# A change to a kernel

A Trainium2 kernel in raw Bass. Each change is traced through the code before it is run; then its result is given, and at the end why.

## The inputs

From the reference program:

~~~python
D_MODEL = 2048
BATCH = 1
SEQ = 256
DEPTH = 1
HEAD_DIM = 64
NSA_HEADS = 16
NSA_KV_HEADS = 2
NSA_HPG = NSA_HEADS // NSA_KV_HEADS
CMP_LEN = 32
CMP_STRIDE = 16
CMP_HIDDEN = 128
SLC_BLOCK = 64
N_SELECT = 16
NSA_WINDOW = 512
FORCE_BONUS = 1e4
SWA_HEADS = 16
SWA_KV_HEADS = 2
SWA_HPG = SWA_HEADS // SWA_KV_HEADS
SWA_WINDOW = 128
REL_BUCKETS = 32
REL_EXACT = 16
REL_MAX_DIST = 2048
PEER_HEADS = 8
PEER_NKEYS = 128
PEER_EXPERTS = PEER_NKEYS * PEER_NKEYS
PEER_QDIM = 256
PEER_TOPK = 16
PEER_CHUNK = 128
Q_BLOCK = 128
NEG = -1e30
RMS_EPS = 1e-6
NSA_Q_W = NSA_HEADS * HEAD_DIM
NSA_KV_W = NSA_KV_HEADS * HEAD_DIM
NSA_GATE_W = NSA_HEADS * 3
SWA_Q_W = SWA_HEADS * HEAD_DIM
SWA_KV_W = SWA_KV_HEADS * HEAD_DIM
MIX_WIDTH = NSA_Q_W + SWA_Q_W
PROJ_SPLITS = (NSA_Q_W, NSA_KV_W, NSA_KV_W, NSA_KV_W, NSA_KV_W, NSA_KV_W, NSA_KV_W, NSA_GATE_W, SWA_Q_W, SWA_KV_W, SWA_KV_W)
PROJ_WIDTH = sum(PROJ_SPLITS)
SLC_OFFSETS = (-1, 0, 1, 2, 3)
MIX_WIDTH_2 = D_MODEL
EPS = 1e-6
def setup_inputs(seed=0):
    out = dict(first_inputs(seed))
    for name, value in second_inputs(seed + 1).items():
        if name != "x":
            out[name + "_2"] = value
    return out
def setup_inputs(seed=0):
    import zlib
    import numpy as np
    out = dict(_drawn_inputs(seed))
    spreads = {}
    factors = {'attn_norm': 5.153,
     'cmp_pos_k': 8.0,
     'sinks': 4.802,
     'ffn_norm': 6.681,
     'norm1_w_2': 2.882,
     'q_norm_w_2': 8.0,
     'k_norm_w_2': 8.0,
     'ssm_conv_b_2': 3.158,
     'ssm_norm_w_2': 4.712,
     'norm2_w_2': 4.253,
     'ffn_conv_b_2': 4.591,
     'd_skip_2': 29.767}
    for name, (base, spread) in spreads.items():
        noise = np.random.default_rng([zlib.crc32(name.encode()), seed]).standard_normal(out[name].shape)
        drawn = base * np.exp(spread * noise) if base else spread * noise
        out[name] = jnp.asarray(drawn.astype(out[name].dtype))
    for name, factor in factors.items():
        out[name] = (out[name] * factor).astype(out[name].dtype)
    return out
~~~

## The kernel

This version passes the check below. Parts that the changes do not touch are left out, as marked.

~~~python
import math
from contextlib import ExitStack
import numpy as np
import concourse.bass as bass
from concourse import mybir
P = 128
T = 256
TT = T // P
D = 2048
KT = D // P
TILE = 2048
RAW = 2
HALF = TILE // 2
SPLIT = 4
LOOKAHEAD = 3
QUAD = 8
N = 512
# ... lines 18 to 20 left out
HEADS = 16
DH = 64
GROUP_HEADS = 8
CMP_LEN, CMP_STRIDE, CMP_HIDDEN = 32, 16, 128
# ... lines 25 to 32 left out
PEER_HEADS, PEER_KEYS, TOPK = 8, 128, 16
# ... lines 34 to 46 left out
FF_GROUPS = 22
EXPERT_QUADS = EXPERT_TILES // 4
CHOICE_QUADS = 12
PICK_ROWS = 4
GATE_QUADS = 16
UNITS = 3 * HEADS
SET = 4
NSA_UNITS = 2 * HEADS
# ... lines 55 to 61 stand in the diff
U32 = mybir.dt.uint32
ALU = mybir.AluOpType
ACT = mybir.ActivationFunctionType
AX = mybir.AxisListType
def build(nc, ins, out):
    ctx = ExitStack()
    with ctx:
        def sb(name, shape, dt=F32):
            return ctx.enter_context(nc.sbuf_tensor(name, shape, dt))
        def sem(name):
            return ctx.enter_context(nc.semaphore(name))
# ... lines 73 to 77 left out
        act_both = sb("act_both", [P, KT, 2, T], F32R)
        act_high, act_low = act_both[:, :, 0, :], act_both[:, :, 1, :]
# ... lines 80 to 85 left out
        bank = ctx.enter_context(nc.psum_tensor("bank", [P, 8, N], F32))
# ... lines 87 to 92 left out
        token_scale = sb("token_scale", [P, T])
# ... lines 94 to 119 left out
        q1 = r1.take(16 * T, "p (c t) -> p c t", c=16)
# ... lines 121 to 149 left out
        bias_swa = r1_cmp.take(HEADS * T, "p (h y) -> p h y", y=T)
# ... lines 151 to 170 left out
        part = r2.take(2 * TT * PEER_HEADS * TOPK, "p (s r) -> p s r", s=2)
# ... lines 172 to 213 left out
        logits2, probs_t2, _, negmax2, expsum2 = attention_buffers(r4)
# ... lines 215 to 271 left out
        swa_bias_landed = [sem(f"swa_bias_landed{n}") for n in range(2)]
# ... lines 273 to 280 left out
        half_used = [sem(f"half_used{b}") for b in range(SPLIT)]
        pair_copied = [sem(f"pair_copied{b}") for b in range(2)]
# ... lines 283 to 316 left out
        picked_turned = sem("picked_turned")
        picked_copied = sem("picked_copied")
        first_ready = [sem(f"first_ready{c}") for c in range(SLOTS)]
        onehots_ready = [sem(f"onehots_ready{c}") for c in range(SLOTS)]
        first_high_ready = [sem(f"first_high_ready{c}") for c in range(SLOTS)]
# ... lines 322 to 327 stand in the diff
        gelu_done = sem("gelu_done")
        hidden_stored = [sem(f"hidden_stored{b}") for b in range(2)]
        mix_landed = [sem(f"mix_landed{b}") for b in range(2)]
        weighed_ready = sem("weighed_ready")
        weighed_high_ready = sem("weighed_high_ready")
# ... lines 333 to 372 left out
        PRIMED = 1
# ... lines 374 to 383 left out
        def half(name, p, quad=0):
            q, p = quad + (quads[name] + p // QUAD), p % QUAD
            return p % SPLIT, p // 2 % RAW, p % 2, 2 * q + p // 4
# ... lines 387 to 390 left out
        def pair(name, g):
            return (groups[name] + g) % 2, (groups[name] + g) // 2
        DOWN_TILES = FF_TILES // 4
        DOWN_HALVES = 2 * DOWN_TILES
        DOWN_USES = [6, 6, 5, 5]
        DOWN_LOADS = [6, 5]
        def up_results(j, first):
            if first:
                b, _ = pair("w_up_2_t", j)
                return bank[:, 2 * b:2 * b + 2, :].rearrange("p b (q t) -> p (b q) t", t=T)
            return bank[:, 4 * j:4 * j + 4, 0:T]
        def wait_pairs(eng, name):
            n = next(n for which, _, n in STREAM if which == name)
            for g in (n - 2, n - 1):
                b, used = pair(name, g)
                eng.wait_ge(pair_copied[b], 2 * (used + 1) + PRIMED)
        def row(ap, n):
            return ap.unsqueeze(len(ap.shape)).to_broadcast([*ap.shape, n])
        def copies(ap, n, at=1):
            shape = list(ap.shape)
            return ap.unsqueeze(at).to_broadcast([*shape[:at], n, *shape[at:]])
        class Steps:
# ... lines 413 to 419 left out
            def link(self, instruction):
                self.note(instruction)
                self.settle()
        units1 = []
        for n in range(UNITS):
            double, j, g = n // (2 * SET), n % (2 * SET) // 2, n % 2
            swa = double >= NSA_UNITS // (2 * SET)
            part_no, branch = (double - 4, 2) if swa else (double // 2, double % 2)
            c, part_of = SET * part_no + j, slice(DH * g, DH * g + DH)
# ... lines 429 to 439 stand in the diff
                  for h in range(HEADS2)]
        FRONT = 24
        SCAN_PE = {name: n + 1 for n, name in enumerate(["x 0", "x 1", "products", "sums 0", "out 0", "sums 1", "out 1", "carried"])}
        SCAN_DVE = {name: n + 1 for n, name in enumerate(
            ["x 0", "x 1", "triangle 0", "products", "decay 0", "triangle 1", "rest", "out 0", "decay 1", "state", "out 1"])}
        best_found = []
        block = ctx.enter_context(nc.Block())
        @block.sync
        def _(sp):
# ... lines 449 to 512 left out
            for g in range(4):
                b, used = pair(name, g)
                sp.wait_ge(pair_copied[b], 2 * (used + 1) + PRIMED)
# ... lines 516 to 519 left out
        def _(pe):
            prime(pe, [*half_used, *gates_done])
            def mm(out_, lhs_t, rhs, start=True, stop=True):
                return pe.matmul(out_, lhs_t, rhs, start=start, stop=stop, skip_group_check=True)
# ... lines 524 to 529 left out
            def take(h):
                b, _, _, used = h
                pe.wait_ge(low_ready[b], used + 1 + PRIMED)
                return [ap[:, :].rearrange("p (k n) -> p k n", k=2) for ap in (high[b], low[b])]
            def take_flat(h):
                b, _, _, used = h
                pe.wait_ge(low_ready[b], used + 1 + PRIMED)
                return high[b], low[b]
            def product(b, halves, lhs, stationary_weights, between=lambda p: None, before=lambda p: None, k0=0, after=lambda k: None):
                every = slice(None)
                for p, h in enumerate(halves):
                    before(p)
                    w = take(h)
                    for k in range(2):
                        kt = k0 + 2 * p + k
                        first, last = p == 0 and k == 0, p == len(halves) - 1 and k == 1
                        if stationary_weights:
                            for n in range(stationary_weights):
                                m = mm3(bank[:, 2 * b + n // 2, T * (n % 2):T * (n % 2) + T],
                                        parts(w, every, k, slice(P * n, P * n + P)), parts(lhs, every, kt, every),
                                        start=first and n % 2 == 0, stop=last)
                        else:
                            for t in range(TT):
                                m = mm3(bank[:, 2 * b + t, :], parts(lhs, every, kt, slice(P * t, P * t + P)),
                                        parts(w, every, k, every), start=first, stop=last)
                        if k:
                            m.then_inc(half_used[h[0]], 1)
                        after(2 * p + k)
                    between(p)
            def product_group(name, g, i=0, stationary_weights=4, between=lambda p: None, before=lambda p: None):
                b, used = pair(name, g)
                pe.wait_ge(pair_copied[b], i * 2 + 2 * used + PRIMED)
                product(b, [half(name, p, i * 2 + g) for p in range(QUAD)], (act_high, act_low), stationary_weights, between, before)
            def wait_copied(name, g):
                b, used = pair(name, g)
                pe.wait_ge(pair_copied[b], 2 * (used + 1) + PRIMED)
# ... lines 566 to 571 left out
            def first_hooks(n, src):
# ... lines 573 to 575 left out
                def between(p):
                    if p < 2:
                        for b in (4 + 2 * p, 5 + 2 * p):
                            turn_block(n, src, b)
                return between, before
            def turn_block(n, src, b):
# ... lines 582 to 584 left out
                elif n in (2, 6) and i == 0:
                    wait_copied("w_out_t" if n == 2 else "w_out_2_t", 4 + quarter)
# ... lines 587 to 611 left out
            def scores2(n):
# ... lines 613 to 615 left out
                mm(bank[:, 4 + n % 2, T:T + P], u["q"][:, 0:P], u["k"][:, 0:P]).then_inc(scores_done, 1)
# ... lines 617 to 623 left out
            def mix2(n):
# ... lines 625 to 632 left out
                mm(bank[:, 7, at:at + DH2], pt[:, T:T + P], u["v"][0]).then_inc(mixed, 1)
# ... lines 634 to 665 left out
            def scan_step(step):
# ... lines 667 to 727 left out
                elif step in (66, 71):
                    g = step // 71
                    pe.wait_ge(ssm_scaled, 2 * g + 2)
                    pe.wait_ge(turned_parts, PARTS0[5] + 4)
                    for i in range(TT):
                        for j in range(4):
# ... lines 734 to 740 stand in the diff
                        m = mm(bank[:, 2 + u["g"], at:at + keys], u["q"][:, tokens], u["k"][:, 0:keys])
                    if n in CMP_SCORES_WITH and at == 0:
                        cmp_scores(CMP_SCORES_WITH[n])
                m.then_inc(scores_done, 2)
            def attention_turn(n):
# ... lines 746 to 758 left out
            def attention_mix(n):
# ... lines 760 to 764 left out
                for g in range(2):
                    mm(chunk_at(j, g, P), units1[n + g]["v"][1], probs_t1[:, g, T:T + P], start=fresh, stop=False)
                for g in range(2):
                    m = mm(chunk_at(j, g), units1[n + g]["v"][0], probs_t1[:, g, 0:T], start=False, stop=u["swa"])
                m.then_inc(mixed, 2)
                if u["branch"] == 1 and j >= 2:
                    pe.wait_ge(cmp_copied, u["part"] + 1)
                    for c in (2 * j - 4, 2 * j - 3):
                        for g in range(2):
                            m = mm(chunk_at(c, g), cmp_v[:, SET * g + c, :], cmp_probs_t[:, u["part"], :], start=False)
# ... lines 775 to 781 stand in the diff
                if slot - 6 in pair_at:
                    attention_turn(pair_at[slot - 6])
                if slot in pair_at:
                    attention_scores(pair_at[slot])
                if slot - 7 in pair_at:
                    attention_mix(pair_at[slot - 7])
            def cmp_scores(part):
                for i in range(TT):
                    for h in range(SET):
                        at = bank[:, 2 + i, 3 * P:N].rearrange("p (g h c) -> p g h c", g=2, c=CMP_PAD)[:, :, h, :]
                        mm(at, q1[:, SET * part + h, P * i:P * i + P], cmp_k[:, :, :])
            def compress(p):
# ... lines 794 to 807 left out
                elif p == 5:
# ... lines 809 to 812 left out
                    mm(bank[:, 5, 0:DH], cmp_hid8[:, :, :, :].rearrange("p g h c -> p (g h c)"), cmp_w2[:, 1, :]).then_inc(cmp_pe, 1)
            def out_group(g, after=lambda k: None, name="w_out_t", lhs=(act_high, act_low), k0=None, between=lambda p: None,
                          before=lambda p: None):
                b, used = pair(name, g)
                pe.wait_ge(pair_copied[b], 2 * used + PRIMED)
                product(b, [half(name, QUAD // 2 * g + p) for p in range(QUAD // 2)], lhs, 0,
                        k0=QUAD * (g // 4) if k0 is None else k0, after=after, between=between, before=before)
# ... lines 820 to 829 left out
            def distance_table():
                pe.wait_ge(tables_landed, 16 * len(TABLES))
                mm(bank[0:2 * HEADS, 2, 0:3 * P], buckets[0:BUCKETS + 2, 0:2 * HEADS], onehot_rev[0:BUCKETS + 2, :]).then_inc(tables_done, 1)
# ... lines 833 to 859 left out
            pe.wait_ge(pair_copied[b], 2 * used + PRIMED)
            pe.wait_ge(tables_copied, 2)
            every = slice(None)
            acts = (act_high, act_low)
            for p in range(QUAD):
                h = half("w_in_t", p, 1)
                w = take(h)
                for k in range(2):
                    kt, first, last = 2 * p + k, p == 0 and k == 0, p == QUAD - 1 and k == 1
                    mm3(bank[:, 4, 0:T], parts(w, every, k, slice(0, P)), parts(acts, every, kt, every), first, last)
                    for t in range(TT):
                        m = mm3(bank[:, 2 * b + t, 0:3 * P], parts(acts, every, kt, slice(P * t, P * t + P)),
                                parts(w, every, k, slice(P, N)), first, last)
# ... lines 873 to 893 stand in the diff
            for g in range(4, 8):
                out_group(g, between=lambda p: turn_column(2, PEER_SCALE, p, g - 5))
            def subkey_scores(g):
                b, used = pair("peer_wq_t", g)
                pe.wait_ge(subkeys_landed, 16)
                pe.wait_ge(pair_copied[b], 2 * (used + 1) + PRIMED)
# ... lines 900 to 906 left out
            for g in range(4):
                if g == 0:
                    product_group("peer_wq_t", g, 0, 4, lambda p: turn_column(2, PEER_SCALE, p, 3), wait_columns(2))
                else:
                    product_group("peer_wq_t", g, between=lambda p: subkey_scores(g - 1) if p == 0 else None)
            def expert_hidden(n, j):
                if j % 2 == 0 and not (isinstance(n, int) and n == 0):
                    pe.wait_ge(hidden_summed, 2 * n + (j // 2 - 1 + PRIMED))
                for p in (2 * j, 2 * j + 1):
                    h = half("experts_u_t", p, n)
                    w_high, w_low = take_flat(h)
                    for k in range(KT // 2):
                        kt, block = KT // 2 * (p % 2) + k, slice(P * k, P * k + P)
                        if isinstance(n, int) and n == 0 and j == 0 and k % 2 == 0:
                            pe.wait_ge(resplit_done, kt // 2 + 1)
                        mm(bank[:, j, :], w_high[:, block], act_both[:, kt, :, :].rearrange("p s t -> p (s t)"),
                           start=kt == 0, stop=False)
                    for k in range(KT // 2):
                        kt, block = KT // 2 * (p % 2) + k, slice(P * k, P * k + P)
                        m = mm(bank[:, j, T:], w_low[:, block], act_high[:, kt, :], start=False, stop=kt == KT - 1)
                    m.then_inc(half_used[h[0]], 1)
# ... lines 928 to 936 left out
            def expert_mix(n, j, start=False, stop=False):
                for p in (2 * j, 2 * j + 1):
# ... lines 939 to 952 left out
                    m.then_inc(half_used[h[0]], 1)
            wait_copied("peer_wq_t", 2)
            for j in range(4):
                if j == 2:
                    wait_copied("peer_wq_t", 3)
# ... lines 958 to 1000 left out
            for g in range(3, 11):
# ... lines 1002 to 1004 left out
                pe.wait_ge(pair_copied[b], 2 * used + PRIMED)
                product(b, [half("w_in_2_t", p, g) for p in range(QUAD)], acts, 0,
                        between=lambda p: scan_step(8 * (g - 3) + p),
                        after=lambda k: attention2_slot(KT * (g - 8) + k) if g >= 8 else None)
# ... lines 1009 to 1015 left out
            def up_product(j, i=0):
                b, used = pair("w_up_2_t", j)
                pe.wait_ge(pair_copied[b], i * 2 + 2 * used + PRIMED)
                for p in range(QUAD):
                    h = half("w_up_2_t", p, i * 2 + j)
                    w_high, w_low = take(h)
# ... lines 1022 to 1029 left out
                    m.then_inc(half_used[h[0]], 1)
# ... lines 1031 to 1035 left out
            def down_product(g, i=0, before=lambda p: None):
                b, used = pair("w_down_2_t", g)
                pe.wait_ge(pair_copied[b], i * 2 + 2 * used + PRIMED)
# ... lines 1039 to 1045 left out
        def _(dve):
            prime(dve, [*low_ready, *pair_copied, weighed_ready, *hidden_ready, hidden_summed])
            steps = Steps(dve, dve_step)
            link, note, settle = steps.link, steps.note, steps.settle
# ... lines 1050 to 1100 left out
            def split_o1(*pairs_):
                for n in pairs_:
                    two = slice(2 * n, 2 * n + 2)
                    dve.wait_ge(turned_high, PARTS0[1] + n + 1)
                    dve.tensor_tensor(act_low[:, two, :], o1[:, two, :], as_f32(act_high[:, two, :]), ALU.subtract).then_inc(turned_parts, 1)
            def group_done(name, g, i=0, between=lambda p: None):
                for p in range(QUAD):
                    split_low(half(name, p + LOOKAHEAD, i * 2 + g))
                    between(p)
                b, _, _, used = half(name, QUAD - 1, i * 2 + g)
                dve.wait_ge(half_used[b], used + 1 + PRIMED)
                return pair(name, g)[0]
# ... lines 1113 to 1151 left out
            def attention_logits(n):
# ... lines 1153 to 1156 left out
                if n in (0, NSA_UNITS // 2):
                    dve.wait_ge(bias_landed[2 * n // NSA_UNITS], 16 * BIAS_PIECES)
                if n in (NSA_UNITS, NSA_UNITS + 2 * SET):
                    dve.wait_ge(swa_bias_landed[(n - NSA_UNITS) // (2 * SET)], 16 * BIAS_PIECES)
# ... lines 1161 to 1166 left out
                last = dve.scalar_tensor_tensor(at[:, :, T + 1:T + 1 + P], scores_[:, :, T:T + P], DH ** -0.5,
# ... lines 1168 to 1186 left out
                    link(dve.tensor_tensor(sums, sums, gate1[:, :, heads, 1 + u["branch"]], ALU.mult))
# ... lines 1188 to 1197 left out
            def cmp_logits_done(part):
                settle()
                link(dve.tensor_reduce(cmp_stat[:, part, 0, :], cmp_rows(part), AX.X, ALU.max))
                dve.tensor_tensor(cmp_rows(part), cmp_rows(part), row(cmp_stat[:, part, 0, :], CMP_PAD), ALU.subtract).then_inc(cmp_shifted, 1)
            def cmp_probs_done(part):
                total, shares = cmp_stat[:, part, 1, :], cmp_stat[:, part, 2, :]
                dve.wait_ge(cmp_act, 3 + part)
# ... lines 1205 to 1211 left out
                dve.tensor_tensor(cmp_logits[:, part, :, :, :, :].rearrange("p i g h c -> p i (g h) c"),
                                  cmp_logits[:, part, :, :, :, :].rearrange("p i g h c -> p i (g h) c"),
                                  copies(valid_c, GROUP_HEADS, at=2), ALU.mult).then_inc(cmp_dve, 1)
            def attention_slot(slot):
                if slot in pair_at:
                    attention_logits(pair_at[slot])
                if slot % 16 == 5 and slot < 32:
                    cmp_logits_done(slot // 16)
                elif slot % 16 == 9 and slot < 32:
                    cmp_probs_done(slot // 16)
                if slot - 3 in pair_at:
                    scale_probs(pair_at[slot - 3])
            def cmp_heads(p):
                if p == 4:
                    dve.wait_ge(cmp_act, 2)
                    dve.tensor_copy(cmp_hid8, copies(cmp_hid[:, :, 1, :], SET, at=2)).then_inc(cmp_dve, 1)
                elif p == 7:
                    dve.wait_ge(cmp_pe, 3)
                    dve.tensor_tensor(cmp_v, copies(bank[:, 5, 0:DH], 2 * SET), row(block_of, DH), ALU.mult)
                    for g in range(2):
                        part_of = slice(DH * g, DH * g + DH)
                        m = dve.tensor_copy(cmp_k[part_of, g, :], bank[part_of, 4, 0:CMP_PAD])
                    m.then_inc(cmp_dve, 1)
            def x_gain(q):
                c, two = 4 * q, slice(4 * q, 4 * q + 4)
                dve.wait_ge(turned, TT * (q + 1))
                dve.tensor_tensor(act_whole[:, two, :].rearrange("p c (i t) -> p i c t", i=TT),
                                  bank[:, 4 + 2 * (q % 2):6 + 2 * (q % 2), :].rearrange("p i (c t) -> p i c t", c=4),
                                  copies(row(gains[:, 0, c:c + 4], P), TT), ALU.mult).then_inc(turned_read, TT)
            def x_low(q):
                two = slice(4 * q, 4 * q + 4)
                dve.wait_ge(turned_high, TT * (q + 1))
                dve.tensor_tensor(act_low[:, two, :], act_whole[:, two, :], as_f32(act_high[:, two, :]), ALU.subtract).then_inc(turned_parts, TT)
# ... lines 1245 to 1254 left out
            for q in range(1, X_QUARTERS):
# ... lines 1256 to 1259 left out
                if q == 1:
                    dve.wait_ge(tables_done, 1)
                    dve.tensor_copy(by_distance[0:2 * HEADS, :], bank[0:2 * HEADS, 2, 0:3 * P]).then_inc(tables_copied, 1)
# ... lines 1263 to 1276 left out
            hb, _, _, done = half("w_in_t", QUAD - 1)
            dve.wait_ge(half_used[hb], done + 1 + PRIMED)
# ... lines 1279 to 1281 left out
            for k in range(2):
                dve.tensor_tensor(k1[:, 2 * k:2 * k + 2, :], bank[:, 2 * b + k, :].rearrange("p (c t) -> p c t", c=2),
                                  copies(token_scale[:, :], 2), ALU.mult).then_inc(pair_copied[b], 1)
# ... lines 1285 to 1288 left out
            for t in range(TT):
                dve.tensor_scalar(v1[:, t, :], bank[:, 2 * b + t, 0:3 * P], stat[:, 2 + t:3 + t], None, ALU.mult).then_inc(pair_copied[b], 1)
            link(dve.tensor_tensor(k1[:, 4, :], bank[:, 4, 0:T], token_scale[:, :], ALU.mult))
            dve.wait_ge(stage1_landed, STAGE1_DMAS)
            for v in range(2):
                src = k1[:, 3 + v, :]
                blocks = bass.AP(tensor=src.tensor, offset=src.offset,
                                 ap=[list(src.ap[0]), [1, CMP_LEN], [CMP_STRIDE, N_CMP]])
                for g in range(2):
                    part_of = slice(DH * g, DH * g + DH)
# ... lines 1299 to 1335 stand in the diff
                b, used = pair("w_out_t", g)
                hb, _, _, done = half("w_out_t", QUAD // 2 * (g + 1) - 1)
                dve.wait_ge(half_used[hb], done + 1 + PRIMED)
# ... lines 1339 to 1346 stand in the diff
                for _ in range(n):
                    if given[0] % 4 == 3 and given[0] > 4:
                        sum_hidden(0, given[0] // 4 - 1)
                    split_low(half("experts_u_t", given[0]))
                    given[0] += 1
            def sum_hidden(n, j):
                at = hidden[:, j % 2, :].rearrange("p (e t) -> p e t", e=2)
                dve.wait_ge(hidden_first, 2 * n + (j + 1))
                dve.tensor_tensor(at, at, bank[:, 2 * (j % 2):2 * (j % 2) + 2, T:], ALU.add).then_inc(hidden_summed, 1)
# ... lines 1356 to 1380 left out
            def resplit_scale(p):
                b, _, _, used = half("peer_wq_t", p, 3)
                dve.wait_ge(half_used[b], used + 1 + PRIMED)
# ... lines 1384 to 1395 left out
            for g in range(4):
# ... lines 1397 to 1403 left out
                for k in range(2):
                    dve.tensor_copy(peer_q[:, 4 * g + 2 * k:4 * g + 2 * k + 2, :].rearrange("p c t -> p (c t)"),
                                    bank[:, 2 * b + k, :]).then_inc(pair_copied[b], 1)
# ... lines 1407 to 1486 left out
            def sum_gates(q, n, j):
# ... lines 1488 to 1490 left out
                dve.tensor_tensor(at, at, gate_parts(c)[:, 1], ALU.add).then_inc(gates_copied[c], 1)
# ... lines 1492 to 1513 left out
                    split_tile_low("experts_u_t", n + (CHOICE_QUADS + GATE_QUADS), j)
# ... lines 1515 to 1530 left out
            def add_mix(*ns):
                for n in ns:
                    t, q = MIX_ORDER[n]
                    b, _, _, used = half("experts_v_t", QUAD * EXPERT_QUADS - 2 + n // 4)
# ... lines 1535 to 1749 left out
            for g in range(11):
# ... lines 1751 to 1760 left out
                hb, _, _, done = half("w_in_2_t", QUAD - 1, g)
# ... lines 1762 to 1773 left out
                if g < 3:
                    dve.wait_ge(pair_copied[b], 2 * (used + 1) + PRIMED)
                if g == 0:
                    dve.wait_ge(narrow_split, 3)
                    dve.tensor_tensor(narrow_w[1][:, 0:KT * SSM_HEADS], dt_w.rearrange("p k n -> p (k n)"),
                                      as_f32(narrow_w[0][:, 0:KT * SSM_HEADS]), ALU.subtract).then_inc(narrow_split, 1)
            for g in range(8):
# ... lines 1781 to 1785 left out
                hb, _, _, done = half("w_out_2_t", QUAD // 2 * (g + 1) - 1)
                dve.wait_ge(half_used[hb], done + 1 + PRIMED)
                for t in range(TT):
                    part_ = resid[:, t, N * (g % 4):N * (g % 4) + N]
                    dve.tensor_tensor(part_, bank[:, 2 * b + t, :], part_, ALU.add).then_inc(pair_copied[b], 1)
            third_column(6, act_whole)
            def scale_up(i, j, first=False):
                b, used = pair("w_up_2_t", j)
                sb_, _, _, used_ = half("w_up_2_t", QUAD - 1, i * 2 + j)
                dve.wait_ge(half_used[sb_], used_ + 1 + PRIMED)
                summed = up_results(j, first)
                if not first:
                    dve.wait_ge(up_halves_copied[j], i + j)
                    dve.tensor_tensor(summed, summed, taps[:, j, :, :], ALU.add).then_inc(up_summed[j], 1)
                    dve.wait_ge(up_summed[j], i + j)
                dve.tensor_tensor(summed, summed, copies(token_scale[:, :], 4), ALU.mult).then_inc(up_scaled[j], 1)
            def conv_step_of(i, j, step, first=False):
# ... lines 1803 to 1805 left out
                if step in (0, 1):
# ... lines 1807 to 1811 left out
                    for q in range(4):
# ... lines 1813 to 1815 left out
                        m.then_inc(conv_step[j] if tap == 1 else conv_done[j] if q < 2 else pair_copied[b], 1)
                elif step == 2:
                    dve.wait_ge(silu_done[j], i + 1)
                    dve.wait_ge(pair_copied[b], 2 * i + 2 * (used + 1) + PRIMED)
# ... lines 1820 to 1825 left out
            def up_group(g, i=0, before=True, first=False):
                for p in range(QUAD):
# ... lines 1828 to 1832 left out
                    elif not before:
                        norm_step(6, 5, act_whole, p)
                        if p == QUAD - 2:
                            dve.wait_ge(scale_spread, UP_SCALE + 1)
                            dve.tensor_copy(token_scale[:, :], bank[:, 4, 0:T]).then_inc(up_scale_taken, 1)
# ... lines 1838 to 1847 left out
            def down_group(b, g, column, last=False):
# ... lines 1849 to 1853 left out
                sb_, _, _, used = down_half(DOWN_HALVES - 1, g)
                dve.wait_ge(half_used[sb_], used + 1 + PRIMED)
                for t in range(TT):
                    part_ = resid[:, t, column]
                    dve.tensor_tensor(part_, bank[:, 2 * b + t, :], part_, ALU.add).then_inc(pair_copied[b], 1)
# ... lines 1859 to 1861 left out
        def _(act):
# ... lines 1863 to 1866 left out
            def split_high(h):
                b, r, which, used = h
                act.wait_ge(raw_landed[r], 16 * used + 16)
                act.wait_ge(half_used[b], used + PRIMED)
                act.activation(high[b][:, :], raw[r][:, HALF * which:HALF * (which + 1)], ACT.Copy
                               ).then_inc(high_ready[b], 1)
            def load_bias(dst, first_head, part_no, piece):
                a = BIAS_COPIES * piece
                at = GROUP_HEADS * part_no
                return act.dma_start(dst[a:a + BIAS_COPIES, at:at + GROUP_HEADS], bass.AP(
                    tensor=bias_copies, offset=P - 1 - a + (first_head + at) * 3 * P,
                    ap=[[BIAS_ROW - 1, BIAS_COPIES], [3 * P, GROUP_HEADS], [1, T]]))
# ... lines 1879 to 1890 left out
            def exps2(n):
                act.wait_ge(logits_ready, 2 * (UNITS + n + 1))
                for at, width, col in ((0, T, UNITS + n), (T + 1, P, n)):
                    part_ = logits2[:, n % 2, at:at + width]
                    act.activation(part_, part_, ACT.Exp, bias=negmax2[:, col:col + 1],
                                   accum_out=expsum2[:, col:col + 1]).then_inc(probs_ready, 1)
            def copy_probs2(n):
                act.wait_ge(probs_turned, UNITS + n + 1)
                if n >= 2:
                    act.wait_ge(mixed, UNITS + n - 1)
# ... lines 1901 to 1908 left out
            def exps1(n):
                act.wait_ge(logits_ready, 2 * (n + 2))
                for u in units1[n:n + 2]:
                    s, at_ = 1 if u["swa"] else 0, logits1[:, (n + u["g"]) % LOGITS1, :]
                    for at, width, col in ((0, T + s, UNITS + u["col"]), (T + 1, P + s, u["col"])):
                        part_ = at_[:, at:at + width]
                        act.activation(part_, part_, ACT.Exp, bias=negmax1[:, col:col + 1],
                                       accum_out=expsum1[:, col:col + 1]).then_inc(probs_ready, 1)
# ... lines 1917 to 1922 left out
                act.activation(probs_t1[:, :, :], bank[:, 4:6, 0:3 * P], ACT.Copy).then_inc(probs_copied, 2)
            def copy_chunks(n):
                if n < 4:
                    act.wait_ge(chunks_done, n + 1)
# ... lines 1927 to 1933 stand in the diff
                if slot - 6 in pair_at:
                    copy_probs1(pair_at[slot - 6])
                if slot in pair_at:
                    exps1(pair_at[slot])
                if slot % 16 == 7 and slot < 32:
                    act.wait_ge(cmp_shifted, slot // 16 + 1)
                    flat = cmp_logits[:, slot // 16, :, :, :, :].rearrange("p i g h c -> p (i g h c)")
                    act.activation(flat, flat, ACT.Exp).then_inc(cmp_act, 1)
# ... lines 1942 to 1946 left out
            def column_squares(name, place, q):
                b, used = pair(name, 4 + q)
                act.wait_ge(pair_copied[b], 2 * (used + 1) + PRIMED)
# ... lines 1950 to 1962 left out
            def split_o1(*pairs_):
                for n in pairs_:
                    two = slice(2 * n, 2 * n + 2)
                    act.wait_ge(chunks_copied, n + 1)
                    act.activation(act_high[:, two, :], o1[:, two, :], ACT.Copy).then_inc(turned_high, 1)
            def x_high(q):
                act.wait_ge(turned_read, TT * (q + 1))
                act.activation(act_high[:, 4 * q:4 * q + 4, :], act_whole[:, 4 * q:4 * q + 4, :], ACT.Copy).then_inc(turned_high, TT)
            x_squares = q1.rearrange("p c t -> p (c t)").rearrange("p (i d) -> p i d", i=TT)
            split_high(half("w_in_t", 0))
            for q in range(X_QUARTERS):
# ... lines 1974 to 1983 left out
                if q == 2:
                    act.wait_ge(tables_copied, 1)
                    act.dma_start(bias_dram[:].rearrange("(h j) -> h j", j=3 * P), by_distance[0:2 * HEADS, :]).then_inc(bias_stored, 16)
# ... lines 1987 to 1994 left out
            for p in range(QUAD):
# ... lines 1996 to 1999 left out
                if p % 2:
                    load_bias(bias_nsa, 0, 0, p // 2).then_inc(bias_landed[0], 16)
            for p in range(QUAD):
                split_high(half("w_in_t", p + LOOKAHEAD, 2))
                if p % 2:
                    load_bias(bias_nsa, 0, 0, QUAD // 2 + p // 2).then_inc(bias_landed[0], 16)
# ... lines 2006 to 2018 left out
                    act.activation(cmp_hid.rearrange("p g v c -> p v g c"), bank[:, 4, 0:2 * CMP_COLUMNS].rearrange(
                        "p (v g c) -> p v g c", v=2, g=2), ACT.Gelu_apprx_tanh).then_inc(cmp_act, 1)
            for g in (3, 4, 5):
                for p in range(QUAD):
                    split_high(half("w_in_t", p + LOOKAHEAD, g))
                    if g == 3:
                        load_bias(bias_nsa, 0, 1, p).then_inc(bias_landed[1], 16)
                    else:
# ... lines 2027 to 2049 stand in the diff
                act.wait_ge(resplit_scaled, p + 1)
                act.activation(act_high[:, 2 * p:2 * p + 2, :], act_raw[:, 2 * p:2 * p + 2, :], ACT.Copy).then_inc(resplit_high, 1)
            for g in range(4):
                for p in range(QUAD):
                    split_high(half("peer_wq_t", p + LOOKAHEAD, g))
                    if g == 0:
                        norm_step(2, 1, act_raw, "w_out_t", attention_squares, p)
# ... lines 2057 to 2059 left out
            def first_hidden(n, j):
                b, _, _, used = half("experts_u_t", 4 * j + 3, n)
                act.wait_ge(half_used[b], used + 1 + PRIMED)
# ... lines 2063 to 2077 left out
                split_tile_high("experts_u_t", n, j)
# ... lines 2079 to 2097 left out
                        split_tile_high("experts_u_t", n, j)
# ... lines 2099 to 2196 left out
            def front_step(step):
# ... lines 2198 to 2229 left out
                elif step in (57, 65):
                    g = step // 65
                    b, used = pair("w_in_2_t", 9 + g)
                    act.wait_ge(pair_copied[b], 2 * (used + 1) + PRIMED)
# ... lines 2234 to 2258 left out
            for g in range(11):
# ... lines 2260 to 2268 left out
                if g == 0:
                    act.wait_ge(stage4_landed, STAGE4_DMAS)
                    act.activation(narrow_w[0][:, 0:KT * SSM_HEADS], dt_w.rearrange("p k n -> p (k n)"), ACT.Copy).then_inc(narrow_split, 1)
# ... lines 2272 to 2278 left out
            def copy_halves(i, j):
                hb, _, _, done = half("w_up_2_t", QUAD - 1, i * 2 + j)
                act.wait_ge(half_used[hb], done + 1 + PRIMED)
# ... lines 2282 to 2324 left out
        def _(pool):
# ... lines 2326 to 2331 left out
            for n in range(CMP_W1_PIECES):
                if n:
                    b, _, _, used = half("w_in_t", n - 1)
                    pool.wait_ge(half_used[b], used + 1 + PRIMED)
# ... lines 2336 to 2342 left out
            pool.wait_ge(logits_ready, 2 * NSA_UNITS)
            for i in range(TT):
                pool.dma_start(resid[:, i, :], ins["x"][0, i * P:(i + 1) * P, :]).then_inc(x_back, 16)
            wait_pairs(pool, "w_out_t")
# ... lines 2347 to 2366 left out
def constants():
# ... lines 2368 to 2372 left out
    return {
        "c_ones": np.ones((P, P)), "c_iota": np.tile(p, (P, 1)), "c_triu": upper,
        "c_low_mask": np.where(upper, 0.0, NEG),
        "c_causal": np.where(p[:, None] + P >= np.arange(T)[None, :], 0.0, NEG),
        "c_onehot_rev": one_hot(T - 1 - np.arange(3 * P)), "c_onehot_cmp": one_hot(np.arange(CMP_FIRST, T)),
        "c_block_of": p[:, None] // CMP_PAD == np.arange(GROUP_HEADS)[None, :], "c_valid": valid,
    }
def tiles_of(w, n):
# ... lines 2381 to 2386 stand in the diff
    def in_rows(v):
        return np.broadcast_to(v, (P, v.size))
    w_in = a["w_in"][0]
    at = np.cumsum([0, HEADS * DH, P, P, P, P, P, P, GATES, HEADS * DH, P, P])
    q_a, kc, vc, ks, vs, kw, vw, gate, q_b, k_b, v_b = (w_in[:, x:y] for x, y in zip(at[:-1], at[1:]))
    def by_pairs(q):
        return q.reshape(D, 2, GROUP_HEADS, DH).transpose(0, 2, 1, 3).reshape(D, HEADS * DH)
    w_out = a["w_out"][0].reshape(2, 2, GROUP_HEADS, DH, D).transpose(0, 2, 1, 3, 4).reshape(D, D)
    w_in = np.concatenate([ks, kw, k_b, kc, vc, vs, vw, v_b, by_pairs(q_a), by_pairs(q_b)], axis=1)
    w_in_2 = a["w_in_2"][0]
    w_up = a["w_up_2"][0].reshape(D, 2, FF_GROUPS, 2 * P).transpose(0, 2, 1, 3).reshape(D, -1)
    u = a["peer_u"][0].reshape(EXPERT_TILES, P, KT, P).transpose(0, 3, 2, 1).reshape(EXPERT_TILES, P, TILE)
    rel = np.concatenate([a["rel_bias"], np.full((1, 2 * HEADS), NEG, np.float32),
                          np.concatenate([np.zeros((1, HEADS), np.float32), np.full((1, HEADS), NEG, np.float32)], axis=1)])
    rel = rel.reshape(-1, 2, 2, GROUP_HEADS // SET, SET).transpose(0, 1, 3, 2, 4).reshape(-1, 2 * HEADS)
    def w1(w):
        return np.tile(w[0].reshape(CMP_LEN, DH, CMP_HIDDEN).transpose(1, 0, 2), (2, 1, 1))
# ... lines 2404 to 2410 stand in the diff
            (4 * SSM_W, 4 * SSM_W + XBC_TILES * P), (0, 2 * SSM_W), (2 * SSM_W, 3 * SSM_W), (3 * SSM_W, 4 * SSM_W))], axis=1), N),
        "w_out_2_t": np.concatenate([tiles_of(a["w_out_2"][0][half], N) for half in (slice(0, D // 2), slice(D // 2, D))]),
        "w_up_2_t": tiles_of(w_up, N), "w_down_2_t": tiles_of(a["w_down_2"][0], N),
        "gate_w": gate.reshape(KT, P, GATES).transpose(1, 0, 2),
        "dt_w": w_in_2[:, -SSM_HEADS:].reshape(KT, P, SSM_HEADS).transpose(1, 0, 2),
        "turn_consts": np.concatenate([np.eye(P), np.stack([column(a["attn_norm"]), ones, column(a["ffn_norm"]), column(a["norm1_w_2"]),
                           np.concatenate([np.repeat(a["q_norm_w_2"].T, 8, 1), np.repeat(a["k_norm_w_2"].T, 8, 1)], axis=1),
                           np.concatenate([ones[:, :8], column(a["ssm_norm_w_2"])], axis=1), column(a["norm2_w_2"])], axis=1).reshape(P, -1)], axis=1),
        "conv1": np.concatenate([a["ssm_conv_w_2"][0], a["ssm_conv_b_2"]], axis=0).reshape(5, XBC_TILES, P).transpose(2, 1, 0),
# ... lines 2420 to 2423 left out
        "cmp_pos": np.stack([np.tile(a["cmp_pos_k"][0].T, (2, 1)), np.tile(a["cmp_pos_v"][0].T, (2, 1))], axis=1),
# ... lines 2425 to 2437 left out
~~~

## The check

Each version is built for the chip and then run in the instruction-level simulator with its race detector on. The run must end, and the outputs must be finite and agree with the reference within bounds. A version can fail by a data race, a semaphore race, a deadlock, NaN or inf, wrong values, a read of memory that it has not written, or a refusal by the build. The simulator fills memory that was never written with NaN and refuses most reads of bytes that still belong to an earlier tile.

## Change 1, to the kernel above

~~~diff
--- before.py
+++ after.py
@@ -55,7 +55,7 @@
 EARLY_UNITS = NSA_UNITS + 8
 WOVEN = 48
 LOGITS1 = 8
-STREAM = [("w_in_t", 24, 6), ("w_out_t", 16, 8), ("peer_wq_t", 16, 4), ("experts_u_t", 128, 0), ("experts_v_t", 128, 0),
+STREAM = [("w_in_t", 24, 2), ("w_out_t", 16, 8), ("peer_wq_t", 16, 4), ("experts_u_t", 128, 0), ("experts_v_t", 128, 0),
           ("w_in_2_t", 44, 11), ("w_out_2_t", 16, 8), ("w_up_2_t", 88, 22), ("w_down_2_t", 44, 4)]
 F32 = mybir.dt.float32
 F32R = mybir.dt.float32r
@@ -322,6 +322,7 @@
         gates_first = [sem(f"gates_first{c}") for c in range(SLOTS)]
         gates_done = [sem(f"gates_done{c}") for c in range(SLOTS)]
         gates_copied = [sem(f"gates_copied{c}") for c in range(SLOTS)]
+        queries_copied = sem("queries_copied")
         gates_stored = [sem(f"gates_stored{b}") for b in range(2)]
         hidden_first = sem("hidden_first")
         hidden_summed = sem("hidden_summed")
@@ -429,11 +430,11 @@
             units1.append(dict(
                 q=q1[part_of, c + (8 if swa else 0), :], k=k1[part_of, branch, :],
                 v=[v1[:, i, P * branch + DH * g:P * branch + DH * g + DH] for i in range(TT)],
-                h=c, swa=swa, g=g, branch=branch, part=part_no, col=SET * (2 * double + g) + j, j=j,
+                h=c, query=c + (8 if swa else 0), swa=swa, g=g, branch=branch, part=part_no, col=SET * (2 * double + g) + j, j=j,
                 round=double - 2 if swa else double // 2))
         CMP_SCORES_WITH = {4 + 16 * part: part for part in range(2)}
         CMP_PROBS_WITH = {8 + 16 * part: part for part in range(2)}
-        slot_of = [u + (8 if u >= EARLY_UNITS else 0) for u in range(UNITS)]
+        slot_of = [u + (0 if u < 44 else 2 if u < 46 else 4) for u in range(UNITS)]
         pair_at = {slot: u for u, slot in enumerate(slot_of) if u % 2 == 0}
         units2 = [dict(q=qk_t[:, h, :], k=qk_t[:, HEADS2 + h, :], v=[v2[:, i, DH2 * h:DH2 * h + DH2] for i in range(TT)],
                        scale=[stat[:, 24 + 8 * (h // 4) + 4 * i + h % 4:25 + 8 * (h // 4) + 4 * i + h % 4] for i in range(TT)])
@@ -734,7 +735,29 @@
                             at = P * (4 * g + j)
                             m = pe.transpose(bank[:, 4 + 2 * g + i, P * j:P * j + P], x_tok[:, i, at:at + P], ident[:, :])
                         m.then_inc(turned, 1)
+            def queries_product(g, after=lambda slot: None, between=lambda p: None):
+                for p in range(QUAD):
+                    h = half("w_in_t", p, g)
+                    w_high, w_low = take_flat(h)
+                    d = 4 * (g - 2) + p // 2
+                    if p % 2 == 0 and d >= 2:
+                        pe.wait_ge(queries_copied, d - 1)
+                    for k in range(KT // 2):
+                        kt, block = KT // 2 * (p % 2) + k, slice(P * k, P * k + P)
+                        mm(bank[:, d % 2, :], w_high[:, block], act_both[:, kt, :, :].rearrange("p s t -> p (s t)"),
+                           start=kt == 0, stop=False)
+                        if k == 5:
+                            after(2 * p)
+                    for k in range(KT // 2):
+                        kt, block = KT // 2 * (p % 2) + k, slice(P * k, P * k + P)
+                        m = mm(bank[:, d % 2, T:], w_low[:, block], act_high[:, kt, :], start=False, stop=kt == KT - 1)
+                    m.then_inc(half_used[h[0]], 1)
+                    after(2 * p + 1)
+                    between(p)
             def attention_scores(n):
+                pe.wait_ge(queries_copied, units1[n]["query"] + 1)
+                if n in CMP_SCORES_WITH:
+                    pe.wait_ge(queries_copied, SET * (CMP_SCORES_WITH[n] + 1))
                 pe.wait_ge(logits_written, n)
                 for tokens, keys, at in ((slice(P, T), T, 0), (slice(0, P), P, T)):
                     for u in units1[n:n + 2]:
@@ -775,7 +798,7 @@
                     m.then_inc(chunks_done, 1)
             def attention_slot(slot):
                 if slot == 0:
-                    wait_copied("w_in_t", 2)
+                    wait_copied("w_in_t", 1)
                 elif slot == 3:
                     pe.wait_ge(cmp_pe, 3)
                     pe.wait_ge(cmp_dve, 4)
@@ -873,21 +896,16 @@
                 m.then_inc(half_used[h[0]], 1)
             pe.wait_ge(narrow_split, 2)
             narrow_product(7, GATES)
-            wait_copied("w_in_t", 1)
-            product(1, [half("w_in_t", p, 2) for p in range(QUAD)], acts, 4, between=compress)
             wait_copied("w_in_t", 0)
+            queries_product(2, between=compress)
             for g in (3, 4, 5):
-                if g > 3:
-                    wait_copied("w_in_t", g - 1)
-                product(0, [half("w_in_t", p, g) for p in range(QUAD)], acts, 4,
-                        after=lambda k: attention_slot(KT * (g - 3) + k))
-            wait_copied("w_in_t", 5)
-            for slot in range(WOVEN, WOVEN + 3):
-                attention_slot(slot)
-            out_group(0, after=lambda k: attention_slot(WOVEN + 3 + k),
+                queries_product(g, after=lambda k: attention_slot(KT * (g - 3) + k))
+            attention_slot(WOVEN)
+            pe.wait_ge(queries_copied, KT)
+            out_group(0, after=lambda k: attention_slot(WOVEN + 1 + k),
                       before=lambda p: pe.wait_ge(turned_parts, PARTS0[1] + p + 1))
             pe.wait_ge(logits_ready, 2 * UNITS)
-            out_group(1, after=lambda k: attention_slot(WOVEN + 3 + QUAD + k))
+            out_group(1, after=lambda k: attention_slot(WOVEN + 1 + QUAD + k))
             out_group(2)
             out_group(3)
             pe.wait_ge(turned_parts, PARTS0[2])
@@ -1299,37 +1317,34 @@
                     m = dve.tensor_tensor(cmp_in[part_of, v, :, g, 0:N_CMP], blocks[part_of],
                                           row(cmp_pos[part_of, v, :], N_CMP), ALU.add)
             m.then_inc(cmp_dve, 1)
-            def copy_queries(g):
-                b, used = pair("w_in_t", g)
-                hb, _, _, done = half("w_in_t", QUAD - 1, g)
+            def copy_queries(d):
+                hb, _, _, done = half("w_in_t", 2 * (d % 4) + 1, 2 + d // 4)
                 dve.wait_ge(half_used[hb], done + 1 + PRIMED)
-                for k in range(2):
-                    c = 4 * (g - 2) + 2 * k
-                    dve.tensor_tensor(q1[:, c:c + 2, :], bank[:, (2 if g == 2 else 0) + k, :].rearrange("p (c t) -> p c t", c=2),
-                                      copies(token_scale[:, :], 2), ALU.mult).then_inc(pair_copied[b], 1)
+                link(dve.tensor_copy(q1[:, d, :], bank[:, d % 2, 0:T]))
+                link(dve.tensor_tensor(q1[:, d, :], q1[:, d, :], bank[:, d % 2, T:], ALU.add))
+                dve.tensor_tensor(q1[:, d, :], q1[:, d, :], token_scale[:, :], ALU.mult).then_inc(queries_copied, 1)
             dve.wait_ge(consts_landed, CONST_DMAS)
-            group_done("w_in_t", 2, between=cmp_heads)
-            copy_queries(2)
-            for g in (3, 4, 5):
+            for g in (2, 3, 4, 5):
                 for p in range(QUAD):
-                    attention_slot(KT * (g - 3) + 2 * p)
+                    if p % 2 == 0 and (g > 2 or p):
+                        copy_queries(4 * (g - 2) + p // 2 - 1)
+                    if g > 2:
+                        attention_slot(KT * (g - 3) + 2 * p)
                     split_low(half("w_in_t", p + LOOKAHEAD, g))
-                    if p == QUAD - 1:
-                        copy_queries(g)
-                    attention_slot(KT * (g - 3) + 2 * p + 1)
-            split_o1(0, 1)
+                    if g > 2:
+                        attention_slot(KT * (g - 3) + 2 * p + 1)
+                    else:
+                        cmp_heads(p)
+            split_o1(0, 1, 2, 3)
+            copy_queries(KT - 1)
             attention_slot(WOVEN)
-            split_o1(2, 3)
-            attention_slot(WOVEN + 1)
-            split_o1(4, 5)
-            attention_slot(WOVEN + 2)
             for g in range(8):
                 for p in range(QUAD // 2):
                     split_low(half("w_out_t", QUAD // 2 * g + p + LOOKAHEAD))
                     columns_step(2, act_raw, p, g - 5)
                     if g < 2:
-                        attention_slot(WOVEN + 3 + QUAD * g + 2 * p)
-                        attention_slot(WOVEN + 4 + QUAD * g + 2 * p)
+                        attention_slot(WOVEN + 1 + QUAD * g + 2 * p)
+                        attention_slot(WOVEN + 2 + QUAD * g + 2 * p)
                 if g == 0:
                     for i in range(TT):
                         dve.wait_ge(x_back, 16 * TT)
@@ -1339,8 +1354,8 @@
                 for t in range(TT):
                     part_ = resid[:, t, N * (g % 4):N * (g % 4) + N]
                     dve.tensor_tensor(part_, bank[:, 2 * b + t, :], part_, ALU.add).then_inc(pair_copied[b], 1)
-                if g == 1:
-                    split_o1(6, 7)
+                if g in (0, 1):
+                    split_o1(4 + 2 * g, 5 + 2 * g)
             third_column(2, act_raw)
             given = [LOOKAHEAD]
             def advance(n=1):
@@ -1927,7 +1942,7 @@
                 else:
                     act.wait_ge(mixed, NSA_UNITS + 4 * (n - 3))
                 act.activation(o1[:, 2 * n:2 * n + 2, :].rearrange("p c t -> p (c t)"), bank[:, 6 + n % 2, :], ACT.Copy).then_inc(chunks_copied, 1)
-            chunks_at = {20: 0, 22: 1, 36: 2, 38: 3, 42: 4, 46: 5, 58: 6, 62: 7}
+            chunks_at = {20: 0, 22: 1, 36: 2, 38: 3, 42: 4, 46: 5, 50: 6, 58: 7}
             def attention_slot(slot):
                 if slot in chunks_at:
                     copy_chunks(chunks_at[slot])
@@ -2027,23 +2042,22 @@
                         load_bias(bias_swa, HEADS, g - 4, p).then_inc(swa_bias_landed[g - 4], 16)
                     attention_slot(KT * (g - 3) + 2 * p)
                     attention_slot(KT * (g - 3) + 2 * p + 1)
-            hb, _, _, done = half("w_in_t", QUAD - 1, 5)
+            hb, _, _, done = half("w_in_t", QUAD - 2, 5)
             act.wait_ge(half_used[hb], done + 1 + PRIMED)
-            split_o1(0, 1)
+            split_o1(0, 1, 2, 3)
             attention_slot(WOVEN)
-            split_o1(2, 3)
-            attention_slot(WOVEN + 1)
-            split_o1(4, 5)
-            attention_slot(WOVEN + 2)
             for g in range(8):
                 for p in range(QUAD // 2):
                     split_high(half("w_out_t", QUAD // 2 * g + p + LOOKAHEAD))
                     columns_step(2, act_raw, "w_out_t", attention_squares, p, g - 5)
                     if g < 2:
-                        attention_slot(WOVEN + 3 + QUAD * g + 2 * p)
-                        attention_slot(WOVEN + 4 + QUAD * g + 2 * p)
-                if g == 1:
-                    split_o1(6, 7)
+                        attention_slot(WOVEN + 1 + QUAD * g + 2 * p)
+                        attention_slot(WOVEN + 2 + QUAD * g + 2 * p)
+                if g == 0:
+                    hb, _, _, done = half("w_in_t", QUAD - 1, 5)
+                    act.wait_ge(half_used[hb], done + 1 + PRIMED)
+                if g in (0, 1):
+                    split_o1(4 + 2 * g, 5 + 2 * g)
             for b in (4, 5):
                 column_high(2, act_raw, b)
             def resplit_highs(p):
@@ -2381,6 +2395,9 @@
     k, columns = w.shape
     w = w.reshape(k // 512, 4, P, columns // n, n).transpose(3, 0, 2, 1, 4)
     return np.ascontiguousarray(w).reshape(-1, P, 4 * n)
+def columns_of(w):
+    k, columns = w.shape
+    return np.ascontiguousarray(w.reshape(k // P, P, columns // P, P).transpose(2, 1, 0, 3)).reshape(-1, P, k)
 def laid_out(a):
     def column(v):
         return v.reshape(-1, P).T
@@ -2404,7 +2421,7 @@
     ones = np.ones((P, KT), np.float32)
     conv2 = np.concatenate([a["ffn_conv_w_2"][0], a["ffn_conv_b_2"]], axis=0)
     out = {
-        "x": a["x"], "w_in_t": tiles_of(w_in, N), "w_out_t": np.concatenate([tiles_of(w_out[half], N) for half in (slice(0, D // 2), slice(D // 2, D))]),
+        "x": a["x"], "w_in_t": np.concatenate([tiles_of(w_in[:, 0:2 * N], N), columns_of(w_in[:, 2 * N:])]), "w_out_t": np.concatenate([tiles_of(w_out[half], N) for half in (slice(0, D // 2), slice(D // 2, D))]),
         "peer_wq_t": tiles_of(a["peer_wq"][0], N), "experts_u_t": u,
         "experts_v_t": a["peer_v"][0].reshape(EXPERT_TILES, P, TILE),
         "w_in_2_t": tiles_of(np.concatenate([w_in_2[:, at:to] for at, to in (
~~~

### Trace

1. The diff, hunk by hunk.
   - `STREAM`: the group count of `w_in_t` goes from 6 to 2.
   - New semaphore `queries_copied`.
   - `units1` gains `query`. `slot_of` moves units 44 and 45 to slots 46 and 47, and units 46 and 47 to slots 50 and 51.
   - PE: new `queries_product` (banks 0 and 1, `half_used`). `attention_scores` waits on `queries_copied`. Slot 0 waits for group 1.
   - PE main line: products 2 to 5 are replaced, and the slots after `WOVEN` shift by 2.
   - DVE: `copy_queries(d)` per column, a new loop, and `split_o1` regrouped.
   - ACT: `chunks_at`, a wait on half `QUAD - 2`, and `split_o1` regrouped.
   - Host: `columns_of`, and the `w_in_t` concatenation.

2. `STREAM`: does a shorter count break later bank pairs? `pair` gives `(groups+g)%2, (groups+g)//2`. The base of `w_out_t` goes from 6 to 2, so parity is kept and `used` drops by 2. The four removed query groups gave `pair_copied` 2 increments each, two groups per pair, so 4 per pair. The formula `2*used+PRIMED` drops by 4. `w_out_t` group 0 waits for 2+PRIMED on pair 0, met by the k1 copies; group 1 waits for the same on pair 1, met by the v1 copies. The counts agree, and later streams shift by the same even number.

3. Layout. `columns_of` reshapes to (kt, p, c, m) and transposes to (c, p, kt, m), giving rows of 2048. The query columns 1024 to 3071 make 16 tiles; `tiles_of(w_in[:, 0:2*N], N)` makes 4*2 = 8. The total is 24, equal to the stream entry. Half p of group 2 lies in tile 8 + p//2, and `d = 4*(g-2)+p//2` gives 0, 0, 1, 1 and so on. Group 5, p=7 gives d=15, tile 23. Within a half, `kt = 8*(p%2)+k` and block `P*k` pick rows kt*128+p. The weight operand is [128,128], the moving operand [128,512], the output one bank.

4. Arithmetic. `start=kt == 0` covers the whole bank once per d. Columns 0:T get Wh·ah; columns T: get Wh·al and then Wl·ah. DVE copies 0:T, adds T:, and multiplies by `token_scale`. Each instruction has at most one PSUM input, respecting the one-tensor-input limit in the Trainium skill's PSUM page. The old code kept the same three products. The first two DVE steps go through `link`, so the read-after-write chain on `q1[:, d, :]` is waited for. If q1 holds a rounded format, two extra roundings appear; its dtype line is left out, and the size is that of the rounding already accepted at the final write.

5. Banks 0 and 1 between PE and DVE. For d=0 and 1 the previous reader is the k1 copy; `wait_copied("w_in_t", 0)` covers it. For d=2 PE waits for `queries_copied` 1, so d=0 is read. For d=15 it waits for 14, so d=13 in bank 1 is read. PE writes d%2 while DVE reads (d-1)%2, which are different banks. `out_group(0)` uses pair 0 and follows `pe.wait_ge(queries_copied, KT)`. The scores use banks 2 and 3, compress 4 to 7, chunks 6 and 7.

6. Removed `wait_copied("w_in_t", 1)` before compress: who guards banks 2 and 3 now? The first writer there is the scores at slot 0, where `wait_copied("w_in_t", 1)` stands. Bank 4 was read by `k1[:, 4, :]` after the v1 increments, so the removed wait never covered that read; compress consumes `cmp_in`, written after it. Its own waits are left out.

7. Can PE, DVE and ACT block each other? DVE at (g, p even) copies the previous d, which needs half p-1, whose low part DVE split at p-4.
   - First trip: group 2, p=2 copies d=0 after PE half 1. PE p=4 needs count 1. `cmp_heads(4)` follows copy 1 (half 3), and `cmp_heads(7)` follows copy 2 (half 5). Both depend on PE and ACT work already allowed.
   - Middle: unit 4 at slot 4 needs count 4; copy 3 is at group 3, p=0. Unit 20 needs 8; copy 7 is at group 4, p=0.
   - Late: unit 40 (query 12) needs 13, from copy 12 at group 5, p=2, before slot 40. Unit 42 needs 14, from p=4. Unit 44 at slot 46 needs 15, from copy 14 at p=6.
   - Last: unit 46 at slot 50 needs 16. PE waits for 16 before `out_group(0)`, and DVE reaches copy 15 after `split_o1(0,1,2,3)`.

8. That `split_o1` on DVE needs `turned_high` from ACT. ACT needs half 6 of group 5 used and `chunks_copied` 4. PE half 6 needs `queries_copied` 14, given at DVE p=4; the chunks are copied at slots 20 to 38. No cycle back to copy 15 appears. PE slot 48 only turns unit 42, scaled on DVE at slot 45.

9. ACT now waits for half `QUAD - 2` only. Does half 7 still read what `split_o1` overwrites? Pairs 0 to 3 write kt 0 to 7 of `act_high`. Half 7 has p%2=1, so both its loops read kt 8 to 15. Half 6 read kt 0 to 7, and its increment sits on its last low product. `act_low` is written by DVE after `turned_high`, hence after the same wait. Pairs 4 and 5 write kt 8 to 11 after ACT's new wait on half `QUAD - 1`, placed before them at the end of g=0; pairs 6 and 7 come later. The suspicion closes on that wait.

10. `turned_parts` order is still n=0 to 7; `out_group(0)` at p waits for n=p. Groups 0 to 3 read kt 0 to 7 only, and `PARTS0[2]` is waited for before group 4.

11. Slots at the tail. PE, DVE and ACT run 48, then 49 to 56, then 57 to 64. Unit 46: scores 50, scale 53, turn 56, mix 57. Unit 44: 46, 49, 52, 53. `copy_chunks(6)` waits for `mixed` 44, reached at PE slot 49 (unit 42), and it is at ACT slot 50. Chunk 7 waits for 48, reached at slot 57, and it is at 58. Chunk 5 needs 40, reached at slot 45, copied at 46. All are copied before their `split_o1`. `pe.wait_ge(logits_ready, 2 * UNITS)` follows PE slot 56, while DVE makes the last logits at slot 50; it protects banks 2 and 3 for `out_group(1)`.

12. Weighing. Counts, banks, layout and waits agree. Left-out lines could still use `groups` of `w_in_t` or `EARLY_UNITS`, but nothing printed does so wrongly. The riskiest access is ACT's overwrite of `act_high` kt 0 to 7 while half 7 runs; `kt = KT // 2 * (p % 2) + k` and the wait on half 6 close it. The forecast is a pass.

Verdict before the run: it passes the check (chance of passing: 84 in 100).

### Result

The version deadlocked.

~~~text
DeadlockException: Deadlock detected!
simulate(): machine quiescent with 48 timeline(s) still parked — deadlock:
  core 0 I-13120: parked on SemWait { wait: SyncWait { sync_type: semaphore, id: 157, ant_name: Some("logits_ready"), wait_mode: sem_ge_imm, wait_value: Some(84), wait_reg: None }, receive_overhead_ns: 8 }
  core 0 I-16688: parked on SemWait { wait: SyncWait { sync_type: semaphore, id: 135, ant_name: Some("pair_copied0"), wait_mode: sem_ge_imm, wait_value: Some(11), wait_reg: None }, receive_overhead_ns: 8 }
  core 0 I-16719: parked on SemWait { wait: SyncWait { sync_type: semaphore, id: 130, ant_name: Some("low_ready3"), wait_mode: sem_ge_reg, wait_value: None, wait_reg: Some("SP_tmp_127") }, receive_overhead_ns: 0 }
  core 0 I-2136: parked on SemWait { wait: SyncWait { sync_type: semaphore, id: 156, ant_name: Some("logits_written"), wait_mode: sem_ge_imm, wait_value: Some(42), wait_reg: None }, receive_overhead_ns: 29 }
[cut]
~~~

## Trying a fix

The wait for `logits_ready` 84 fits ACT's `exps1(40)`, since 2 * (40 + 2) = 84. PE, at `attention_scores(42)`, waits for `logits_written` 42. Both need DVE's `attention_logits(40)`, which waits for `16 * BIAS_PIECES` on `swa_bias_landed[1]`. ACT issues piece p of that half at group 5, trip p, but slot 40 stands in trip 4. ACT therefore parks before pieces 5 to 7 are issued, and DVE waits for them. The old `slot_of` put unit 40 at slot 48, behind all eight pieces; the new `slot_of` line set the cycle off. All pieces must be issued before ACT's slot 40. Two per trip in trips 0 to 3 do that and keep the earlier slots. Units 16 and 32 meet their bias loads complete, at slots 16 and 32.

~~~diff
--- before.py
+++ after.py
@@ -2039,6 +2039,9 @@
                     if g == 3:
                         load_bias(bias_nsa, 0, 1, p).then_inc(bias_landed[1], 16)
-                    else:
-                        load_bias(bias_swa, HEADS, g - 4, p).then_inc(swa_bias_landed[g - 4], 16)
+                    elif g == 4:
+                        load_bias(bias_swa, HEADS, 0, p).then_inc(swa_bias_landed[0], 16)
+                    elif p < QUAD // 2:
+                        for piece in (2 * p, 2 * p + 1):
+                            load_bias(bias_swa, HEADS, 1, piece).then_inc(swa_bias_landed[1], 16)
                     attention_slot(KT * (g - 3) + 2 * p)
                     attention_slot(KT * (g - 3) + 2 * p + 1)
~~~

The eight pieces of the second half are issued in trips 0 to 3, before ACT's slot 40, and the semaphore total is unchanged. The first piece still goes out at trip 0, so the same columns are not touched earlier than before, only other partitions of them. Likely no reader of an aliased buffer is still open there, but the layout of `r1_cmp` is left out. Another fault at the moved tail slots could have been hidden. Chance of passing: 80 in 100.

The patched version passed the check.

The run confirms the cure, though not on a chip. It adds no wait and gives up none of the change, only the spacing of one bias piece per trip in group 5. That there are eight pieces rests on `for p in range(QUAD)`, since the value of `BIAS_PIECES` is left out. That nothing live shares the buffer in `r1_cmp` was a guess at left-out lines; the passing check raised no objection to it.

## Why change 1 failed

The rule that decides the case comes from the code: ACT issues its DMAs in program order, and a wait of its own holds back every load written after it. A result that ACT waits for must therefore not depend on a load that ACT issues later.

Before the change the offset of 8 from `EARLY_UNITS` on protected these lines. It kept unit 40 out of the group 5 loop altogether, so `exps1(40)` stood behind the last load. A chip would hang too, since the debugging page of the Trainium skill lists unsatisfiable semaphore waits as a hang cause.

The trace in hindsight. Step 7 went wrong. It placed unit 40 at slot 40 and tested only the query: "unit 40 (query 12) needs 13". It treated `queries_copied` as the only new demand of the earlier slot. DVE's `if n in (NSA_UNITS, NSA_UNITS + 2 * SET)` names unit 40 as well, and ACT's `load_bias(bias_swa, HEADS, g - 4, p)` stands as context in the diff, with `attention_slot` in the same loop. Setting piece 5 against slot 40 would have shown the cycle.

Step 1 is incomplete: what it says of units 44 to 47 is true, but it lists only these as moved. The old rule added 8 from unit 40 on, so units 40 to 43 moved too, from slots 48 to 51 back to slots 40 to 43. Step 12's "waits agree" falls with step 7. Steps 2, 5 and 9 hold, on the pair counts, banks 0 and 1, and the overwrite of `act_high`; the patched version passes with those lines unchanged.

To carry over. When a change moves a unit to an earlier slot, list every wait keyed to that unit number on each engine, DMA landings included. Then check that the issuing engine sends all awaited pieces before any wait of its own that depends on that unit's result.
